# A change to a kernel

A Trainium2 kernel in Tile. Each change is traced through the code before it is run; then its result is given, and at the end why.

## The inputs

From the reference program:

~~~python
D_MODEL = 2048
BATCH = 1
SEQ = 256
DEPTH = 1
CHUNK = 64
D_MIX = D_MODEL
D_CONV = D_MIX // 2
D_SSM = D_MIX - D_CONV
CONV_WIDTH = 31
SSM_GROUP = 16
SSM_GROUPS = D_SSM // SSM_GROUP
SSM_STATE = 64
N_MEM = 256
MEM_HEADS = 4
MEM_HEAD_DIM = D_MODEL // MEM_HEADS
PEER_HEADS = 8
PEER_KEYS = 128
PEER_EXPERTS = PEER_KEYS * PEER_KEYS
PEER_DKEY = 128
PEER_HALF = PEER_DKEY // 2
PEER_TOPK = 16
PEER_BLOCK = 128
EPS = 1e-6
kernel_name = "hybrid_conv_s5_peer_memxattn"
F32 = jnp.float32
~~~

The reference program's inputs, by name, type and shape:

~~~text
x: float32 [1, 256, 2048]
mem: float32 [1, 256, 2048]
norm_mix_g: float32 [1, 2048]
w_in: float32 [1, 2048, 3072]
conv_w: float32 [1, 31, 1024]
conv_b: float32 [1, 1024]
conv_ln_g: float32 [1, 1024]
conv_ln_b: float32 [1, 1024]
ssm_lam_re: float32 [1, 64, 64]
ssm_lam_im: float32 [1, 64, 64]
ssm_log_dt: float32 [1, 64]
ssm_b_re: float32 [1, 64, 64, 16]
ssm_b_im: float32 [1, 64, 64, 16]
ssm_c_re: float32 [1, 64, 16, 64]
ssm_c_im: float32 [1, 64, 16, 64]
ssm_d: float32 [1, 1024]
ssm_glu_w: float32 [1, 1024, 1024]
grp_norm_conv_g: float32 [1, 1024]
grp_norm_ssm_g: float32 [1, 1024]
w_out: float32 [1, 2048, 2048]
norm_mem_g: float32 [1, 2048]
mem_norm_g: float32 [1, 2048]
w_q_mem: float32 [1, 2048, 2048]
w_kv_mem: float32 [1, 2048, 4096]
w_o_mem: float32 [1, 2048, 2048]
norm_ffn_g: float32 [1, 2048]
peer_w_q: float32 [1, 2048, 1024]
peer_keys: float32 [1, 8, 2, 128, 64]
peer_u: float32 [1, 16384, 2048]
peer_v: float32 [1, 16384, 2048]
final_norm_g: float32 [2048]
~~~

## The kernel

This version passes the check below. Parts that the changes do not touch are left out, as marked.

~~~python
import math
from contextlib import ExitStack
import concourse.bass as bass
import concourse.tile as tile
from concourse import mybir
from concourse.masks import make_identity
from concourse._compat import with_exitstack
F32 = mybir.dt.float32
F32R = mybir.dt.float32r
BF16 = mybir.dt.bfloat16
I32 = mybir.dt.int32
U32 = mybir.dt.uint32
AF = mybir.ActivationFunctionType
ALU = mybir.AluOpType
AX = mybir.AxisListType
PSUM = bass.MemoryType.PSUM
DRAM = bass.MemoryType.DRAM
P = 128
T = 256
NTT = T // P
D = 2048
KT = D // P
CH = 1024
CQ = CH // P
CW = 31
PAD = CW - 1
KG = 2
AHEAD = 500
S5_AHEAD = 700
NPAIR = 32
NS = 64
NH = 4
HD = D // NH
PH = 8
TOPK = 16
NSLOT = PH * TOPK
NB = 128
EPS = 1e-6
MAGIC = 12582912.0
TWO_PI_HI = 6.28125
TWO_PI_LO = 2.0 * math.pi - 6.28125
NEG = -3.0e38
GATHER_BUFS = 5
KD = 6
DU = KD * P
DG = D - DU
GROUPS = ((1, 1, 2, 2, 2), (2, 2, 2, 2))
GC = 576
GU = 64
DC = D - GC
COLS = [slice(c, min(c + 512, DC)) for c in range(0, DC, 512)]
NCH = len(COLS)
VG_BUFS = 6
VR_BUFS = 4
LRB = 4
NWHOLE = 1
POOL_M = 0
W_IN, W_K, W_V = True, True, True
TAIL_AT = 110
ROUTE_RATE = 2.9
DENSE_RATE = 1.0
BUILD_RATE = 2.9
R_X = "APAV"
R_BY = ("PAAA", "PAVPAPVA")
@with_exitstack
def trunk(ctx, tc, a, out, dbg=None):
    nc = tc.nc
    V, S, G, PE, SY = nc.vector, nc.scalar, nc.gpsimd, nc.tensor, nc.sync
    def bc(ap, shape):
        return ap.to_broadcast(shape)
    consts = ctx.enter_context(tc.tile_pool(name="consts", bufs=1))
    small = ctx.enter_context(tc.tile_pool(name="small", bufs=4))
    dram = ctx.enter_context(tc.tile_pool(name="dram", bufs=1, space=DRAM))
    ident = consts.tile([P, P], F32, name="ident")
    make_identity(nc, ident)
    ones = consts.tile([P, P], F32, name="ones")
    V.memset(ones, 1.0 / CH)
    eps_t = consts.tile([P, 1], F32, name="eps_t")
    V.memset(eps_t, EPS)
    iota = consts.tile([P, T], F32, name="iota")
    G.iota(iota.bitcast(I32), pattern=[[1, T]], base=0, channel_multiplier=0)
    V.tensor_copy(iota, iota.bitcast(I32))
    identb = consts.tile([P, P], BF16, name="identb")
    V.tensor_copy(identb, ident)
    negp = consts.tile([P, 1], F32, name="negp")
    G.iota(negp.bitcast(I32), pattern=[[0, 1]], base=0, channel_multiplier=-1)
    V.tensor_copy(negp, negp.bitcast(I32))
    h_dram = dram.tile([T, D], F32, name="h_dram")
    def split(hi, lo, src):
        S.copy(hi, src)
        V.tensor_sub(lo, src, hi.bitcast(F32))
    def row_bcast(vec):
        return bass.AP(tensor=vec.tensor, offset=vec.offset, ap=[[0, P], [1, D]])
    def rstd_of(dst, ssq, n):
        S.activation(dst, ssq, AF.Sqrt, bias=eps_t[: dst.shape[0]], scale=1.0 / n)
        V.reciprocal(dst, dst)
    def row_rstd(ssq, name):
        r = consts.tile([P, NTT], F32, name=name)
        V.tensor_reduce(r, ssq, axis=AX.X, op=ALU.add)
        rstd_of(r, r, D)
        return r
    wbx = ctx.enter_context(ExitStack())
    uctx = ctx.enter_context(ExitStack())
    with ExitStack() as wctx:
        atx = wctx.enter_context(ExitStack())
        wp = wctx.enter_context(tc.tile_pool(name="wp", bufs=3, side="right"))
        at = atx.enter_context(tc.tile_pool(name="at", bufs=1))
        psm = wctx.enter_context(tc.tile_pool(name="psm", bufs=3, space=PSUM))
        pst = wctx.enter_context(tc.tile_pool(name="pst", bufs=2, space=PSUM))
        def act_tiles(pool=None):
            pool = pool or at
            hi = [pool.tile([P, 4, T], F32R, name=f"aT_hi{j}") for j in range(KT // 4)]
            lo = [pool.tile([P, 4, T], F32R, name=f"aT_lo{j}") for j in range(KT // 4)]
            return hi, lo
        def whole_matmuls(ps, x, raw, j, begin, end, rows_out):
            for i in range(KG):
                k = (j - (KT // KG - NWHOLE)) * KG + i
                first, last = begin and i == 0, end and i == KG - 1
                if rows_out:
                    for tt in range(NTT):
                        PE.matmul(ps[tt], x[:, k, tt * P:(tt + 1) * P], raw[:, i, :], start=first, stop=last)
                else:
                    for cb in range(4):
                        PE.matmul(ps[cb // 2][:, cb % 2, :], raw[:, i, cb * P:(cb + 1) * P], x[:, k, :],
                                  start=first and cb % 2 == 0, stop=last and cb % 2 == 1, skip_group_check=True)
        def linear(x, w, c0, ncol, evac, rows_out, kt=KT, korder=None, pool_lo=False, ahead=AHEAD, whole=None):
            xh, xl = x
            js = korder or range(kt // KG)
            for n, c in enumerate(range(c0, c0 + ncol, 512)):
                ps = [psm.tile([P, 512] if rows_out else [P, 2, T], F32, name="mm", tag="mm") for _ in range(2)]
                for m, j in enumerate(js):
                    with tc.high_priority(offset=ahead):
                        raw = wp.tile([P, KG, 512], F32, name="w_raw", bufs=5)
                        SY.dma_start(raw, w[j * KG * P:(j + 1) * KG * P, c:c + 512].rearrange("(k p) c -> p k c", p=P))
                        full = whole is not None and j >= kt // KG - NWHOLE
                        if full:
                            whole_matmuls(ps, whole, raw, j, m == 0, m == len(js) - 1, rows_out)
                            continue
                        hi = wp.tile([P, KG, 512], F32R, name="w_hi")
                        lo = wp.tile([P, KG, 512], F32R, name="w_lo")
                        S.copy(hi, raw)
                        if pool_lo and m % 2 == POOL_M:
                            G.tensor_sub(raw, raw, hi.bitcast(F32))
                            S.copy(lo, raw)
                        else:
                            V.tensor_sub(lo, raw, hi.bitcast(F32))
                    for i in range(KG):
                        k = j * KG + i
                        first, last = m == 0 and i == 0, m == len(js) - 1 and i == KG - 1
                        ah, al = xh[k // 4][:, k % 4, :], xl[k // 4][:, k % 4, :]
                        if rows_out:
                            for tt in range(NTT):
                                o = ps[tt]
                                ts = slice(tt * P, (tt + 1) * P)
                                PE.matmul(o, ah[:, ts], hi[:, i, :], start=first, stop=False)
                                PE.matmul(o, ah[:, ts], lo[:, i, :], start=False, stop=False)
                                PE.matmul(o, al[:, ts], hi[:, i, :], start=False, stop=last)
                        else:
                            for cb in range(4):
                                o = ps[cb // 2][:, cb % 2, :]
                                wh = hi[:, i, cb * P:(cb + 1) * P]
                                wl = lo[:, i, cb * P:(cb + 1) * P]
                                PE.matmul(o, wh, ah, start=first and cb % 2 == 0, stop=False, skip_group_check=True)
                                PE.matmul(o, wh, al, start=False, stop=False, skip_group_check=True)
                                PE.matmul(o, wl, ah, start=False, stop=last and cb % 2 == 1, skip_group_check=True)
                for half in range(2):
                    evac(n, half, ps[half])
                yield n
        def run(g):
            for _ in g:
                pass
        h1_dram = dram.tile([P, NTT, D], F32, name="h1_dram")
        k_dram = dram.tile([P, KT, T], F32, name="k_dram")
        v_dram = dram.tile([P, NTT, D], F32, name="v_dram")
        with ExitStack() as mctx:
            rows = mctx.enter_context(tc.tile_pool(name="rows", bufs=1))
            mp = mctx.enter_context(tc.tile_pool(name="mp", bufs=1))
            s5w = mctx.enter_context(tc.tile_pool(name="s5w", bufs=2))
            psb = mctx.enter_context(tc.tile_pool(name="psb", bufs=1, space=PSUM))
            def load_norm(src, gain, name):
                ssq = consts.tile([P, NTT, 4], F32, name=f"ssq_{name}")
                x = act_tiles()
                xw = mp.tile([P, NWHOLE * KG, T], F32, name="x_whole")
                for n in range(4):
                    cs_ = slice(512 * n, 512 * n + 512)
                    xc = rows.tile([P, NTT, 512], F32, name="xc", bufs=2)
                    SY.dma_start(xc, src[:, cs_].rearrange("(t p) d -> p t d", p=P))
                    gb = rows.tile([P, 512], F32, name="gb", bufs=2)
                    SY.dma_start(gb, row_bcast(gain)[:, cs_])
                    for tt in range(NTT):
                        junk = rows.tile([P, 512], F32, name="sqj")
                        S.activation(junk, xc[:, tt, :], AF.Square, accum_out=ssq[:, tt, n:n + 1])
                    V.tensor_mul(xc, xc, bc(gb[:, None, :], [P, NTT, 512]))
                    for tt in range(NTT):
                        pt = pst.tile([P, 4, P], F32, name="pt", tag="pt")
                        for i in range(4):
                            PE.transpose(pt[:, i, :], xc[:, tt, i * P:(i + 1) * P], ident)
                        ts = slice(tt * P, (tt + 1) * P)
                        split(x[0][n][:, :, ts], x[1][n][:, :, ts], pt)
                        k0 = max(KT - NWHOLE * KG - 4 * n, 0)
# ... lines 201 to 203 left out
                r8 = small.tile([P, NTT], F32, name="r8")
                V.tensor_scalar(r8, r, float(CH), None, op0=ALU.mult)
                dg = mp.tile([P, NTT, P], F32, name="dg", bufs=1)
                pr = pst.tile([P, T], F32, name="pr", tag="pt")
                for tt in range(NTT):
                    V.tensor_scalar(dg[:, tt, :], ident, r8[:, tt:tt + 1], None, op0=ALU.mult)
                    PE.matmul(pr[:, tt * P:(tt + 1) * P], ones, dg[:, tt, :], start=tt == 0, stop=tt == 1,
                              skip_group_check=True)
                rb = mp.tile([P, T], F32, name="rstd_bc")
                V.tensor_copy(rb, pr)
                return x, xw, r, rb
            def scaled(dst, ps, rb):
                S.copy(dst, ps)
                G.tensor_mul(dst, dst, bc(rb[:, None, :], [P, 2, T]))
            xT, xW, _, rbx = load_norm(a["x"], a["norm_mix_g"], "x")
            uT = mp.tile([P, CQ, T], F32, name="uT")
            run(linear(xT, a["w_in"], 2 * CH, CH, lambda n, half, ps: V.tensor_mul(
                uT[:, 4 * n + 2 * half:4 * n + 2 * half + 2, :], ps, bc(rbx[:, None, :], [P, 2, T])), False, ahead=0))
            lamr = rows.tile([NPAIR, P], F32, name="lamr", tag="gb", bufs=2)
            SY.dma_start(lamr, a["ssm_lam_re"].rearrange("(j w) p -> j (w p)", w=2))
            lami = rows.tile([NPAIR, P], F32, name="lami", tag="gb", bufs=2)
            SY.dma_start(lami, a["ssm_lam_im"].rearrange("(j w) p -> j (w p)", w=2))
            ldt = mp.tile([NPAIR, 2], F32, name="ldt")
            SY.dma_start(ldt, a["ssm_log_dt"].rearrange("(j w) -> j w", w=2))
            dtt = mp.tile([NPAIR, 2], F32, name="dtt")
            S.activation(dtt, ldt, AF.Exp)
            pack = mp.tile([NPAIR, 4, P], F32, name="pack")
            dtb = bc(dtt[:, :, None], [NPAIR, 2, NS])
            V.tensor_copy(pack[:, 0, :], lamr)
            V.tensor_copy(pack[:, 1, :], lami)
# ... lines 234 to 237 left out
            ptp = pst.tile([P, 4, P], F32, name="pt", tag="pt")
            for i in range(4):
                PE.transpose(ptp[:, i, :NPAIR], pack[:, i, :], ident[:NPAIR, :NPAIR])
            lam = mp.tile([P, 4, NPAIR], F32, name="lam")
            V.tensor_copy(lam, ptp[:, :, :NPAIR])
            lr, li, er, ei = (lam[:, i, :] for i in range(4))
            sc = mp.tile([P, 16, NPAIR], F32, name="sc")
            def s(i):
                return sc[:, i, :]
            rad = mp.tile([P, NPAIR], F32, name="rad")
# ... lines 248 to 254 left out
            fh = mp.tile([P, NPAIR], F32R, name="fh")
            S.copy(fh, s(2))
            fl = mp.tile([P, NPAIR], F32, name="fl")
            V.tensor_sub(fl, s(2), fh.bitcast(F32))
            S.activation(s(3), s(2), AF.Sin, scale=6.283185)
            S.activation(s(4), s(2), AF.Sin, scale=math.pi)
            V.tensor_mul(s(5), s(4), s(4))
            V.tensor_scalar(s(5), s(5), -2.0, 1.0, op0=ALU.mult, op1=ALU.add)
# ... lines 263 to 278 left out
            BT = [mp.tile([P, 2, CQ, P], F32R, name=f"BT{i}") for i in range(2)]
            CT = mp.tile([P, 2, CQ, P], F32, name="CT")
            for half in range(2):
                js = slice(half * 16, half * 16 + 16)
                braw = rows.tile([P, 2, 16, 16], F32, name="braw", tag="xc", bufs=2)
                for i, nm in enumerate(("ssm_b_re", "ssm_b_im")):
                    SY.dma_start(braw[:, i], a[nm].rearrange("(j w) p h -> (w p) j h", w=2)[:, js, :])
                bbd = rows.tile([P, 2, 16, 2, 16], F32, name="bbd", tag="xc", bufs=2)
                V.memset(bbd, 0.0)
                tb = rows.tile([P, 2, 16, 16], F32, name="tb", tag="sqj")
                for i, (u, v, op) in enumerate(((cr, ci, ALU.subtract), (ci, cr, ALU.add))):
                    V.tensor_mul(tb[:, 0], braw[:, 0], bc(u[:, js, None], [P, 16, 16]))
                    V.tensor_mul(tb[:, 1], braw[:, 1], bc(v[:, js, None], [P, 16, 16]))
                    for w in range(2):
                        ws = slice(w * NS, (w + 1) * NS)
                        V.tensor_tensor(bbd[ws, i, :, w, :], tb[ws, 0], tb[ws, 1], op=op)
                for i in range(2):
                    pt = pst.tile([P, 4, P], F32, name="pt", tag="pt")
# ... lines 297 to 300 left out
            par_i = mp.tile([P, 1], I32, name="par_i")
            G.iota(par_i, pattern=[[0, 1]], base=0, channel_multiplier=1)
            V.tensor_scalar(par_i, par_i, 4, 1, op0=ALU.logical_shift_right, op1=ALU.bitwise_and)
            par = mp.tile([P, 2], F32, name="par")
            V.tensor_copy(par[:, 1:2], par_i)
            V.tensor_scalar(par[:, 0:1], par[:, 1:2], -1.0, 1.0, op0=ALU.mult, op1=ALU.add)
            for i, nm in enumerate(("ssm_c_re", "ssm_c_im")):
                craw = rows.tile([P, CQ, NS], F32, name="craw", tag="xc", bufs=2)
                SY.dma_start(craw, a[nm].rearrange("(q g) h p -> (g h) q p", q=CQ))
                cbd = rows.tile([P, CQ, 2, NS], F32, name="cbd", tag="xc", bufs=2)
# ... lines 311 to 313 left out
                for hh in range(2):
                    pt = pst.tile([P, 4, P], F32, name="pt", tag="pt")
                    for q in range(4):
                        PE.transpose(pt[:, q, :], cbd[:, hh * 4 + q].rearrange("p w s -> p (w s)"), ident)
                    S.copy(CT[:, i, hh * 4:hh * 4 + 4, :], pt)
            vecs = mp.tile([6 * CQ, P], F32, name="vecs")
            for i, nm in enumerate(("conv_b", "conv_ln_g", "conv_ln_b", "grp_norm_conv_g", "grp_norm_ssm_g",
                                    "ssm_d")):
                SY.dma_start(vecs[i * CQ:(i + 1) * CQ, :], a[nm].rearrange("(q p) -> q p", p=P))
            cw = rows.tile([CW, CH], F32, name="cw", tag="xc", bufs=2)
            SY.dma_start(cw, a["conv_w"])
            pt = pst.tile([P, 4, P], F32, name="pt", tag="pt")
            PE.transpose(pt[:, 0, :6 * CQ], vecs, ident[:6 * CQ, :6 * CQ])
            colv = mp.tile([P, 6, CQ], F32, name="colv")
            V.tensor_copy(colv.rearrange("p a q -> p (a q)"), pt[:, 0, :6 * CQ])
            cwT = mp.tile([P, CQ, CW], F32, name="cwT")
            for hh in range(2):
                pt = pst.tile([P, 4, P], F32, name="pt", tag="pt")
                for q in range(4):
                    qq = hh * 4 + q
                    PE.transpose(pt[:, q, :CW], cw[:, qq * P:(qq + 1) * P], ident[:CW, :CW])
                V.tensor_copy(cwT[:, hh * 4:hh * 4 + 4, :], pt[:, :, :CW])
            iot_c = mp.tile([P, T], F32, name="iot_c")
            V.tensor_scalar(iot_c, iota, -float(P), None, op0=ALU.add)
            cpad = mp.tile([P, CQ, PAD + T], F32, name="cpad")
            V.memset(cpad[:, :, :PAD], 0.0)
            def ev_a(n):
                return lambda _, half, ps: scaled(cpad[:, 4 * n + 2 * half:4 * n + 2 * half + 2, PAD:], ps, rbx)
            def ev_g(n):
                def f(_, half, ps):
                    sg = s5w.tile([P, 2, T], F32, name="sg", tag="sg")
                    scaled(sg, ps, rbx)
                    S.activation(sg, sg, AF.Sigmoid)
                    o = cpad[:, 4 * n + 2 * half:4 * n + 2 * half + 2, PAD:]
                    V.tensor_mul(o, o, sg)
                return f
            def s5_tables(q):
                shp = [P, 4, T]
                v = sn = s5w.tile(shp, F32, name="sn")
                w = s5w.tile(shp, F32, name="ph_w", bufs=1)
                n = cs = s5w.tile(shp, F32, name="cs")
                for i in range(4):
                    S.activation(v[:, i, :], iot_c, AF.Copy, scale=fh.bitcast(F32)[:, 4 * q + i:4 * q + i + 1])
                    S.activation(w[:, i, :], iot_c, AF.Copy, scale=fl[:, 4 * q + i:4 * q + i + 1])
                G.tensor_add(n, v, w)
                G.tensor_scalar(n, n, 1.0, MAGIC, op0=ALU.mult, op1=ALU.add)
# ... lines 360 to 362 left out
                V.tensor_scalar(v, v, 0.5, -0.5, op0=ALU.min, op1=ALU.max)
                S.activation(cs, v, AF.Sin, scale=math.pi)
                S.activation(sn, v, AF.Sin, scale=6.283185)
                S.activation(cs, cs, AF.Square, scale=math.sqrt(2.0))
                S.activation(cs, cs, AF.Copy, scale=-1.0, bias=1.0)
                return sn, cs
            def s5_body(q, tables):
                sn, cs = tables
                shp = [P, 4, T]
                zr = s5w.tile(shp, F32, name="zr", tag="s5a")
                zi = s5w.tile(shp, F32, name="zi", tag="s5b")
                t1 = s5w.tile(shp, F32, name="t1", tag="s5c", bufs=1)
                t2 = s5w.tile(shp, F32, name="t2", tag="s5d", bufs=1)
                uh, ul = (s5w.tile([P, T], F32R, name=nm, bufs=1) for nm in ("uh", "ul"))
                split(uh, ul, uT[:, q, :])
                for hh in range(2):
                    hs = slice(2 * hh, 2 * hh + 2)
                    bu = psb.tile([P, 2, 2, T], F32, name="bu")
                    for i in range(2):
                        for jj in range(2):
                            jl = 2 * hh + jj
                            ps = slice(32 * jl, 32 * jl + 32)
                            for b, x, st, sp in ((0, uh, True, False), (0, ul, False, False), (1, uh, False, True)):
                                PE.matmul(bu[:, jj, i, :], BT[b][ps, i, q, :], x[ps, :], start=st, stop=sp)
                    V.tensor_mul(zr[:, hs], bu[:, :, 0], cs[:, hs])
# ... lines 388 to 397 left out
                t3 = s5w.tile(shp, F32, name="t3", tag="s5c", bufs=1)
                t4 = s5w.tile(shp, F32, name="t4", tag="s5d", bufs=1)
# ... lines 400 to 403 left out
                yp = psb.tile([P, T], F32, name="yp")
# ... lines 405 to 411 left out
            def s5_next():
                q = s5["q"]
                if q < CQ:
                  with tc.high_priority(offset=S5_AHEAD):
                    now = s5["tables"]
                    s5["tables"] = s5_tables(q + 1) if q + 1 < CQ else None
                    s5_body(q, now)
                    s5["q"] = q + 1
# ... lines 420 to 425 left out
            def ev_k(n, half, ps):
                t = s5w.tile([P, 2, T], F32, name="kv_ev", tag="sg")
                scaled(t, ps, rbm)
                SY.dma_start(k_dram[:, 4 * n + 2 * half:4 * n + 2 * half + 2, :], t)
            def ev_v(n, tt, ps):
                t = s5w.tile([P, 512], F32, name="kv_ev", tag="sg")
                S.activation(t, ps, AF.Copy, scale=rstd_e[:, tt:tt + 1])
                SY.dma_start(v_dram[:, tt, 512 * n:512 * n + 512], t)
            for _ in linear(memT, a["w_kv_mem"], 0, D, ev_k, False, pool_lo=True, whole=memW if W_K else None):
                s5_next()
            kv_v = linear(memT, a["w_kv_mem"], D, D, ev_v, True, pool_lo=True, whole=memW if W_V else None)
            run(kv_v)
            for j in range(2):
                z = uT[:, 4 * j:4 * j + 4, :]
                S.activation(z, z, AF.Gelu_apprx_tanh)
            def chan_sum(parts):
                ps = pst.tile([P, T], F32, name="chs", tag="pt")
                for q in range(CQ):
                    PE.matmul(ps, ones, parts[q // 4][:, q % 4, :], start=q == 0, stop=q == CQ - 1)
                return ps
            def squares(src):
                out = []
                for j in range(2):
                    t = s5w.tile([P, 4, T], F32, name="sqh", tag="s5b")
                    S.activation(t, src[:, 4 * j:4 * j + 4, :], AF.Square)
                    out.append(t)
                return out
            def chan_rstd(ps):
                r = mp.tile([P, T], F32, name="ch_r", bufs=2)
                S.activation(r, ps, AF.Sqrt, bias=eps_t, scale=1.0)
                V.reciprocal(r, r)
                return r
            def group_norm(src, col, hi, lo):
                r = chan_rstd(chan_sum(squares(src)))
                for j in range(2):
                    for q in range(4 * j, 4 * j + 4):
                        V.scalar_tensor_tensor(src[:, q, :], src[:, q, :], colv[:, col, q:q + 1], r, op0=ALU.mult,
                                               op1=ALU.mult)
                    split(hi[j], lo[j], src[:, 4 * j:4 * j + 4, :])
            zs = ([s5w.tile([P, 4, T], F32R, name="zh", tag="sn") for _ in range(2)],
                  [s5w.tile([P, 4, T], F32R, name="zl", tag="cs") for _ in range(2)])
            for j in range(2):
                split(zs[0][j], zs[1][j], uT[:, 4 * j:4 * j + 4, :])
            def ev_glu(n, half, ps):
                sg = s5w.tile([P, 2, T], F32, name="sg", tag="sg")
                S.activation(sg, ps, AF.Sigmoid)
                o = uT[:, 4 * n + 2 * half:4 * n + 2 * half + 2, :]
                V.tensor_mul(o, o, sg)
# ... lines 474 to 476 left out
            def ev_half(n, tt, ps):
                t = rows.tile([P, 512], F32, name="xh", tag="xc", bufs=2)
                cs_ = slice(512 * n, 512 * n + 512)
                SY.dma_start(t, a["x"][tt * P:(tt + 1) * P, cs_])
                V.tensor_add(t, t, ps)
                SY.dma_start(h1_dram[:, tt, cs_], t)
            run(linear(yT, a["w_out"], 0, D, ev_half, True, korder=list(range(4, 8))))
            acc = mp.tile([P, CQ, T], F32, name="acc")
            for k in range(CW):
# ... lines 486 to 497 left out
            for q in range(CQ):
                S.activation(acc[:, q, :], acc[:, q, :], AF.Silu, bias=colv[:, 2, q:q + 1],
                             scale=colv[:, 1, q:q + 1])
            group_norm(acc, 3, yT[0][:2], yT[1][:2])
        at2 = wctx.enter_context(tc.tile_pool(name="at2", bufs=1, side="right", reuse_waits="tile"))
        psa = wctx.enter_context(tc.tile_pool(name="psa", bufs=2, space=PSUM))
        with ExitStack() as actx:
            ap_ = actx.enter_context(tc.tile_pool(name="ap", bufs=1, reuse_waits="tile"))
            h = ap_.tile([P, NTT, D], F32, name="h")
            for n in range(4):
                SY.dma_start(h[:, :, 512 * n:512 * n + 512], h1_dram[:, :, 512 * n:512 * n + 512])
            def gained(x, gain, ssq, spill=None):
                gbs = {}
                def ev(n, tt, ps):
                    cs_ = slice(512 * n, 512 * n + 512)
                    if tt == 0:
                        gbs[n] = ap_.tile([P, 512], F32, name="gb", bufs=2)
# ... lines 515 to 517 left out
                    hg = ap_.tile([P, 512], F32, name="hg", bufs=3)
# ... lines 519 to 524 left out
                    junk = ap_.tile([P, 512], F32, name="sqj")
                    S.activation(junk, o, AF.Square, accum_out=ssq[:, tt, n:n + 1])
                    pt = pst.tile([P, 4, P], F32, name="pt", tag="pt")
                    for i in range(4):
                        PE.transpose(pt[:, i, :], hg[:, i * P:(i + 1) * P], ident)
                    ts = slice(tt * P, (tt + 1) * P)
                    split(x[0][n][:, :, ts], x[1][n][:, :, ts], pt)
                return ev
            ssq_m = consts.tile([P, NTT, 4], F32, name="ssq_m")
            hT = act_tiles(at2)
            ev_h = gained(hT, a["norm_mem_g"], ssq_m)
            run(linear(yT, a["w_out"], 0, D, ev_h, True, korder=list(range(4))))
            rstd_m = row_rstd(ssq_m, "rstd_m")
            isc = 1.0 / math.sqrt(HD)
# ... lines 539 to 542 left out
            def hi_lo(shape, name):
                return [ap_.tile(shape, F32R, name=f"{name}{i}", bufs=1) for i in range(2)]
            def ev_q(hd, half, ps):
                if half == 0:
                    kT = hi_lo([P, 4, T], "kT")
                    vN = hi_lo([P, NTT, HD], "vN")
                    for x, src in ((kT, k_dram[:, 4 * hd:4 * hd + 4, :]), (vN, v_dram[:, :, hd * HD:(hd + 1) * HD])):
                        raw = ap_.tile(list(src.shape), F32, name="kv_raw", bufs=2)
                        SY.dma_start(raw, src)
                        split(*x, raw)
                    qTs[hd] = hi_lo([P, 4, T], "qT"), kT, vN
                qT, kT, vN = qTs[hd]
                split(qT[0][:, 2 * half:2 * half + 2, :], qT[1][:, 2 * half:2 * half + 2, :], ps)
                if half == 0:
                    return
                pT = hi_lo([P, NTT, T], "pT")
                for lt in range(NTT):
                    ls = slice(lt * P, (lt + 1) * P)
                    ss = psa.tile([P, T], F32, name="ss")
                    for k in range(4):
                        for x, y in terms:
                            PE.matmul(ss, qT[x][:, k, ls], kT[y][:, k, :], start=k == 0 and x + y == 0,
                                      stop=k == 3 and x == 1)
                    st = small.tile([P, 4], F32, name="sm_st")
                    V.reduce_max(st[:, 0:1], ss, axis=AX.X)
                    V.tensor_scalar(st[:, 1:2], st[:, 0:1], rstd_m[:, lt:lt + 1], -1.0, op0=ALU.mult, op1=ALU.mult)
                    e = ap_.tile([P, T], F32, name="e", bufs=2)
                    S.activation(e, ss, AF.Exp, bias=st[:, 1:2], scale=rstd_m[:, lt:lt + 1], accum_out=st[:, 2:3])
                    V.reciprocal(st[:, 3:4], st[:, 2:3])
                    V.tensor_scalar(e, e, st[:, 3:4], None, op0=ALU.mult)
                    pt = pst.tile([P, NTT, P], F32, name="ppt", tag="pt")
                    for mt in range(NTT):
                        PE.transpose(pt[:, mt, :], e[:, mt * P:(mt + 1) * P], ident)
                    split(pT[0][:, :, ls], pT[1][:, :, ls], pt)
                for d2 in range(2):
                    po = psa.tile([P, 2, T], F32, name="po", tag="ss")
                    for di in range(2):
                        d0 = (2 * d2 + di) * P
                        for mt in range(NTT):
                            for x, y in terms:
                                PE.matmul(po[:, di, :], vN[x][:, mt, d0:d0 + P], pT[y][:, mt, :],
                                          start=mt == 0 and di == 0 and x + y == 0,
                                          stop=mt == NTT - 1 and di == 1 and x == 1, skip_group_check=True)
                    split(oT[0][hd][:, 2 * d2:2 * d2 + 2, :], oT[1][hd][:, 2 * d2:2 * d2 + 2, :], po)
            kraw = ap_.tile([P, PH, 2, NS], F32, name="kraw")
            for hh in range(PH):
                SY.dma_start(kraw[:, hh], a["peer_keys"][hh].rearrange("s n k -> n s k"))
            kbd = at2.tile([P, PH, 2, P], F32, name="kbd")
            V.memset(kbd, 0.0)
            for g in range(2):
                pt = pst.tile([P, 4, P], F32, name="pt", tag="pt")
                for i in range(4):
                    PE.transpose(pt[:, i, :], kraw[:, 4 * g + i].rearrange("n s k -> n (s k)"), ident)
                V.tensor_copy(kbd[:NS, 4 * g:4 * g + 4, 0, :], pt[:NS])
                V.tensor_copy(kbd[NS:, 4 * g:4 * g + 4, 1, :], pt[NS:])
            run(linear(hT, a["w_q_mem"], 0, D, ev_q, False))
            ssq_f = consts.tile([P, NTT, 4], F32, name="ssq_f")
            fT = act_tiles(at2)
            hg_dram = dram.tile([P, NTT, D], F32, name="hg_dram")
            run(linear(oT, a["w_o_mem"], 0, D, gained(fT, a["norm_ffn_g"], ssq_f, hg_dram), True))
            rstd_f = row_rstd(ssq_f, "rstd_f")
        atx.close()
        ffn = wctx.enter_context(tc.tile_pool(name="ffn", bufs=1, side="right"))
        wb_p = wbx.enter_context(tc.tile_pool(name="wb_p", bufs=1))
        WB = wb_p.tile([P, NB, P], F32, name="WB")
        spare = [NB * P]
        def host(n):
            spare[0] -= n
            return WB.rearrange("p b t -> p (b t)")[:, spare[0]:spare[0] + n]
        rt = uctx.enter_context(tc.tile_pool(name="rt", bufs=1))
        up = uctx.enter_context(tc.tile_pool(name="up", bufs=1))
        gp = uctx.enter_context(tc.tile_pool(name="gp", bufs=GATHER_BUFS))
        hnF = up.tile([P, NTT, DG], F32, name="hnF")
        hnT = up.tile([P, KD, T], F32, name="hnT")
        eqs = [host(2 * TOPK * TOPK) for _ in range(2)]
        cands = host(2 * TOPK * TOPK)
        top_r = [host(n * PH * TOPK) for n in (2, 2, 2, 1, 2, 2)]
        sco = [host(PH * 2 * P).rearrange("p (h s n) -> p h s n", h=PH, s=2) for _ in range(NTT)][::-1]
        free_blocks = spare[0] // P
        def ev_pq(n, half, ps):
            qp = ffn.tile([P, 2, T], F32, name="qp", bufs=2)
            S.copy(qp, ps)
            hh = 4 * n + 2 * half
            for tt in range(NTT):
                ss = psa.tile([P, 2, 2 * P], F32, name="ss")
                for i in range(2):
                    PE.matmul(ss[:, i, :], qp[:, i, tt * P:(tt + 1) * P], kbd[:, hh + i].rearrange("p s n -> p (s n)"),
                              start=i == 0, stop=i == 1, skip_group_check=True)
                S.activation(sco[tt][:, hh:hh + 2].rearrange("p h s n -> p h (s n)"), ss, AF.Copy,
                             scale=rstd_f[:, tt:tt + 1])
        run(linear(fT, a["peer_w_q"], 0, PH * P, ev_pq, False))
        r8 = small.tile([P, NTT], F32, name="r8")
        V.tensor_scalar(r8, rstd_f, float(CH), None, op0=ALU.mult)
        dg = ffn.tile([P, NTT, P], F32, name="dg")
        pr = pst.tile([P, T], F32, name="pr", tag="pt")
        for tt in range(NTT):
            V.tensor_scalar(dg[:, tt, :], ident, r8[:, tt:tt + 1], None, op0=ALU.mult)
            PE.matmul(pr[:, tt * P:(tt + 1) * P], ones, dg[:, tt, :], start=tt == 0, stop=tt == 1,
                      skip_group_check=True)
        rbf = ffn.tile([P, T], F32, name="rbf")
        S.copy(rbf, pr)
        for n in range((KD + 3) // 4):
            w = min(KD - 4 * n, 4)
            o = hnT[:, 4 * n:4 * n + w, :]
            G.tensor_add(o, fT[0][n].bitcast(F32)[:, :w, :], fT[1][n].bitcast(F32)[:, :w, :])
            G.tensor_mul(o, o, bc(rbf[:, None, :], [P, w, T]))
        for tt in range(NTT):
            part = hnF[:, tt, :]
            SY.dma_start(part, hg_dram[:, tt, DU:])
            S.activation(part, part, AF.Copy, scale=rstd_f[:, tt:tt + 1])
    class Route:
        def __init__(self, tt):
            self.tt = tt
            self.mx, self.ix, self.ixf = (x.rearrange("p (h s k) -> p h s k", h=PH, s=2) for x in top_r[:3])
            self.pos = top_r[3].rearrange("p (h k) -> p h k", h=PH).bitcast(U32)
            self.ab, self.abf = (x.rearrange("p (s h k) -> p s h k", s=2, h=PH) for x in top_r[4:])
            self.ix, self.ab = self.ix.bitcast(U32), self.ab.bitcast(U32)
            self.tm = rt.tile([P, PH, TOPK], F32, name="tm", bufs=2)
            self.II = rt.tile([P, 2, PH, TOPK], F32, name="II", bufs=2)
            self.idx = rt.tile([P, PH, TOPK], I32, name="idx", bufs=2)
            self.uidx = rt.tile([P, PH, TOPK], I32, name="uidx", bufs=2)
            self.act = rt.tile([P, NSLOT], F32, name="act", bufs=2)
        def top16(self, vals, m16, i16):
            V.max(m16[:, 0:8], vals)
            yield
            V.max_index(i16[:, 0:8], m16[:, 0:8], vals)
            yield
            V.match_replace(vals, m16[:, 0:8], vals, NEG)
            yield
            V.max(m16[:, 8:16], vals)
            yield
            V.max_index(i16[:, 8:16], m16[:, 8:16], vals)
            yield
        def heads(self, g):
            start = sum(GROUPS[self.tt][:g])
            return start, GROUPS[self.tt][g]
        def group(self, g):
            h0, GH = self.heads(g)
            hs = slice(h0, h0 + GH)
            mx, ix, ixf, ab, abf, II, pos = self.mx, self.ix, self.ixf, self.ab, self.abf, self.II, self.pos
            for hh in range(h0, h0 + GH):
                for sd in range(2):
                    yield from self.top16(sco[self.tt][:, hh, sd, :], mx[:, hh, sd, :], ix[:, hh, sd, :])
            V.tensor_copy(ixf[:, hs], ix[:, hs])
            cand = cands[:, :GH * TOPK * TOPK].rearrange("p (h c) -> p h c", h=GH)
            for i in range(GH):
                hh = h0 + i
                shp = [P, TOPK, TOPK]
                V.tensor_tensor(cand[:, i, :].rearrange("p (x y) -> p x y", x=TOPK),
                                bc(mx[:, hh, 0, :, None], shp), bc(mx[:, hh, 1, None, :], shp), op=ALU.add)
                yield
                yield from self.top16(cand[:, i, :], self.tm[:, hh, :], pos[:, hh, :])
            V.tensor_scalar(ab[:, 0, hs], pos[:, hs], 4, None, op0=ALU.logical_shift_right)
            V.tensor_scalar(ab[:, 1, hs], pos[:, hs], 15, None, op0=ALU.bitwise_and)
            V.tensor_copy(abf[:, :, hs], ab[:, :, hs])
            for sd in range(2):
                eq = eqs[sd][:, :GH * TOPK * TOPK].rearrange("p (h k x) -> p h k x", h=GH, k=TOPK)
                shp = [P, GH * TOPK, TOPK]
                V.tensor_tensor(eq.rearrange("p h k x -> p (h k) x"),
                                bc(abf[:, sd, hs].rearrange("p h k -> p (h k)")[:, :, None], shp),
                                bc(iota[:, None, :TOPK], shp), op=ALU.is_equal)
                yield
                G.tensor_mul(eq, eq, bc(ixf[:, hs, sd, None, :], [P, GH, TOPK, TOPK]))
                yield
                V.tensor_reduce(II[:, sd, hs], eq, axis=AX.X, op=ALU.add)
                yield
            V.scalar_tensor_tensor(self.idx[:, hs], II[:, 0, hs], float(P), II[:, 1, hs], op0=ALU.mult, op1=ALU.add)
            V.tensor_scalar(self.uidx[:, hs], self.idx[:, hs], float(D // GU), float(DU // GU), op0=ALU.mult,
                            op1=ALU.add)
        def gates(self):
            gate = rt.tile([P, PH, TOPK], F32, name="gate")
            gs = rt.tile([P, 2, PH], F32, name="gs")
            V.tensor_sub(gate, self.tm, bc(self.tm[:, :, 0:1], [P, PH, TOPK]))
            S.activation(gate, gate, AF.Exp)
            yield
            V.tensor_reduce(gs[:, 0], gate, axis=AX.X, op=ALU.add)
            V.reciprocal(gs[:, 1], gs[:, 0])
            V.tensor_mul(gate, gate, bc(gs[:, 1, :, None], [P, PH, TOPK]))
            V.tensor_scalar(vidx[self.tt], self.idx.rearrange("p h k -> p (h k)"), float(D // GU), float(DC // GU),
                            op0=ALU.mult, op1=ALU.add)
            self.i2b = rt.tile([P, NSLOT], BF16, name="i2b", bufs=2)
            S.copy(self.i2b, self.II[:, 1].rearrange("p h k -> p (h k)"))
            yield
            pt = psu.tile([P, 3, P], F32, name="ptc", tag="pw")
# ... lines 727 to 729 left out
            self.tr = lr_p.tile([P, 3, P], F32, name="tr", bufs=2)
            S.copy(self.tr, pt)
            self.cT = lr_p.tile([P, P], F32, name="cT", bufs=2)
            self.dn = lr_p.tile([P, P], F32, name="dn", bufs=2)
            yield
        def act_rows(self):
            pt = psu.tile([P, P], F32, name="ptc", tag="pw")
            PE.transpose(pt, self.act, ident)
            self.aT = lr_p.tile([P, P], F32, name="aT", bufs=2)
            S.copy(self.aT, pt)
        def weigh(self, ts):
            dn = self.dn[:, ts]
            V.tensor_add(dn, dn, self.aT[:, ts])
            S.activation(dn, dn, AF.Gelu_apprx_tanh)
            V.tensor_mul(self.cT[:, ts], dn, self.tr[:, 0, ts])
        def coefs(self):
            pt = psu.tile([P, P], F32, name="ptc", tag="pw")
            PE.transpose(pt, self.cT, ident)
            S.copy(coef[self.tt], pt)
        def dots(self, g, each):
            table = a["peer_u"].rearrange("e (q c) -> (e q) c", c=GU)
            h0, GH = self.heads(g)
            for hh in range(h0, h0 + GH):
                for k in range(TOPK):
                    u = gp.tile([P, DG], F32, name="u")
                    G.indirect_dma_start(out=u, out_offset=None, in_=table,
                                         in_offset=bass.IndirectOffsetOnAxis(ap=self.uidx[:, hh, k:k + 1], axis=0))
                    j = hh * TOPK + k
                    V.scalar_tensor_tensor(u, u, 1.0, hnF[:, self.tt, :], op0=ALU.mult, op1=ALU.mult,
                                           accum_out=self.act[:, j:j + 1])
                    each()
    coef = [consts.tile([P, NSLOT], F32, name=f"coef{tt}") for tt in range(NTT)]
    vidx = [consts.tile([P, NSLOT], I32, name=f"vidx{tt}") for tt in range(NTT)]
    wa_p = ctx.enter_context(tc.tile_pool(name="wa_p", bufs=1, side="right", reuse_waits="tile"))
    lr_x = ctx.enter_context(ExitStack())
    lr_p = lr_x.enter_context(tc.tile_pool(name="lr_p", bufs=LRB, side="right", reuse_waits="tile"))
    psx = ctx.enter_context(ExitStack())
    psu = psx.enter_context(tc.tile_pool(name="psu", bufs=2, space=PSUM))
    W = [wa_p.tile([P, NB, P], F32, name="WA"), WB]
    def dense():
        for b in range(NB):
            if b == free_blocks - free_blocks % 2:
                run(routing)
            raw = lr_p.tile([P, DU], F32, name="raw", bufs=4)
            SY.dma_start(raw, a["peer_u"][b * P:(b + 1) * P, :DU])
            pt = psu.tile([P, KD, P], F32, name="ut")
            for k in range(KD):
                PE.transpose(pt[:, k, :], raw[:, k * P:(k + 1) * P], ident)
            ut = lr_p.tile([P, KD, P], F32, name="ut", bufs=2)
            S.copy(ut, pt)
            if b % 2 == 0:
                ps = psu.tile([P, 2, T], F32, name="sy")
            for k in range(KD):
                PE.matmul(ps[:, b % 2, :], ut[:, k, :], hnT[:, k, :], start=k == 0 and b % 2 == 0,
                          stop=k == KD - 1 and b % 2 == 1, skip_group_check=True)
            if b % 2:
                for tt in range(NTT):
                    S.copy(W[tt][:, b - 1:b + 1, :], ps[:, :, tt * P:(tt + 1) * P])
            yield
    def one_hot(R, i1T, t, by):
        if by == "P":
            G.tensor_scalar(R, iota[:, :P], i1T[:, t:t + 1], 1.0, op0=ALU.is_equal, op1=ALU.mult)
        elif by == "A":
            S.activation(R, iota[:, :P], AF.Abs, bias=i1T[:, t:t + 1], scale=-1.0)
            S.activation(R, R, AF.Relu, bias=1.0, scale=-1.0)
        else:
            V.tensor_scalar(R, iota[:, :P], i1T[:, t:t + 1], None, op0=ALU.is_equal)
    def extract(route, g):
        R = lr_p.tile([P, 4, P], F32, name="R", tag="raw", bufs=4)
        pb = psu.tile([P, 4, P], F32, name="pb", tag="ut")
        for i in range(4):
            PE.matmul(pb[:, i, :], bc(identb[:, 4 * g + i:4 * g + i + 1], [P, P]), route.i2b, start=i == 0, stop=i == 3,
                      skip_group_check=True)
            one_hot(R[:, i, :], route.tr[:, 1], 4 * g + i, R_X[i])
        yield
        E = lr_p.tile([P, 4, P], F32, name="E", tag="ut", bufs=2)
        S.activation(E, pb, AF.Abs, bias=negp[:, 0:1], scale=1.0)
        S.activation(E, E, AF.Relu, bias=1.0, scale=-1.0)
        yield
        y = psu.tile([P, 4, P], F32, name="y", tag="sy")
        for i in range(4):
            PE.matmul(y[:, i, :], E[:, i, :], W[route.tt][:, :, 4 * g + i], start=i == 0, stop=i == 3,
                      skip_group_check=True)
        yield
        for i in range(4):
            junk = lr_p.tile([P, P], BF16, name="junk", bufs=1)
# ... lines 816 to 819 left out
    def build(route, g, R=None, by=None):
        i1T, i2T = route.tr[:, 1], route.tr[:, 2]
        if by:
            R = lr_p.tile([P, 4, P], F32, name="R", tag="raw", bufs=4)
        pw = psu.tile([P, 4, P], F32, name="pw")
        for i in range(4):
            t = 4 * g + i
            L = lr_p.tile([P, P], F32, name="L")
            if by:
                one_hot(R[:, i, :], i1T, t, by[t % len(by)])
            V.tensor_scalar(L, iota[:, :P], i2T[:, t:t + 1], route.cT[:, t:t + 1], op0=ALU.is_equal, op1=ALU.mult)
            PE.matmul(pw[:, i, :], L, R[:, i, :], start=i == 0, stop=i == 3, skip_group_check=True)
            if i % 2:
                yield
# ... lines 834 to 836 left out
    def route_all():
        for tt in range(NTT):
            if tt:
                routes[tt] = Route(tt)
            for g in range(len(GROUPS[tt])):
                yield from routes[tt].group(g)
                ready.add((tt, g))
    class Pace:
        def __init__(self, gen, rate):
            self.gen, self.rate, self.due = gen, rate, 0.0
        def __call__(self):
            self.due += self.rate
            while self.due >= 1.0:
                self.due -= 1.0
                next(self.gen, None)
    def settle():
# ... lines 853 to 857 left out
        for g in range(P // 4):
            R = yield from extract(r, g)
            r.weigh(slice(4 * g, 4 * g + 4))
            if last:
                yield from build(r, *last)
# ... lines 863 to 873 left out
    dense_gen = dense()
    paces = (Pace(routing, ROUTE_RATE), Pace(dense_gen, DENSE_RATE))
    def each_a():
        for p in paces:
            p()
# ... lines 879 to 882 left out
    settling = settle()
    pace = Pace(settling, BUILD_RATE)
    for g in range(len(GROUPS[1])):
        while (1, g) not in ready:
# ... lines 887 to 890 left out
    routes[1].act_rows()
    routes[1].weigh(slice(0, P))
    for g in range(P // 4):
        run(build(routes[1], g, by=R_BY[1]))
    routes[1].coefs()
    uctx.close()
    vraw_p = ctx.enter_context(tc.tile_pool(name="vraw_p", bufs=VR_BUFS, reuse_waits="tile"))
    psx.close()
    lr_x.close()
    pacc_a = ctx.enter_context(tc.tile_pool(name="pacc_a", bufs=1, space=PSUM, reuse_waits="tile"))
    vs = ctx.enter_context(tc.tile_pool(name="vs", bufs=2, reuse_waits="tile"))
    vg = ctx.enter_context(tc.tile_pool(name="vg", bufs=VG_BUFS, reuse_waits="tile"))
    pacc_b = ctx.enter_context(tc.tile_pool(name="pacc_b", bufs=1, space=PSUM, reuse_waits="tile"))
    acc = [p.tile([P, NCH, 512], F32, name="acc") for p in (pacc_a, pacc_b)]
    accg = [vs.tile([P, GC], F32, name=f"accg{tt}", bufs=1) for tt in range(NTT)]
    for tt in range(NTT):
        SY.dma_start(accg[tt], h_dram[tt * P:(tt + 1) * P, DC:])
    def gathered():
        table = a["peer_v"].rearrange("e (q c) -> (e q) c", c=GU)
        for tt in range(NTT):
            for j in range(NSLOT):
                v = vg.tile([P, GC], F32, name="v")
                G.indirect_dma_start(out=v, out_offset=None, in_=table,
                                     in_offset=bass.IndirectOffsetOnAxis(ap=vidx[tt][:, j:j + 1], axis=0))
                V.scalar_tensor_tensor(accg[tt], v, coef[tt][:, j:j + 1], accg[tt], op0=ALU.mult, op1=ALU.add)
                yield
    def used(tt, i):
        b = 8 + i * (D // P)
        return W[tt][:, b:b + D // P, :].rearrange("p b t -> p (b t)")
    h3, sq = ([used(tt, i) for tt in range(NTT)] for i in range(2))
    gF = used(0, 2)
    def load_tail():
        SY.dma_start(gF, row_bcast(a["final_norm_g"]))
        for tt in range(NTT):
            SY.dma_start(h3[tt][:, :DC], h_dram[tt * P:(tt + 1) * P, :DC])
    gathering = gathered()
    done = 0
    for b in range(NB):
        if b == TAIL_AT:
            load_tail()
        wh = vs.tile([P, NTT, P], F32R, name="wh")
        wl = vs.tile([P, NTT, P], F32R, name="wl")
        for tt in range(NTT):
            split(wh[:, tt, :], wl[:, tt, :], W[tt][:, b, :])
        vr = vraw_p.tile([P, DC], F32, name="vr")
        SY.dma_start(vr, a["peer_v"][b * P:(b + 1) * P, :DC])
        vh = vs.tile([P, DC], F32R, name="vh")
        vl = vs.tile([P, DC], F32R, name="vl")
        split(vh, vl, vr)
        for tt in range(NTT):
# ... lines 941 to 948 left out
    for tt in range(NTT):
        st = small.tile([P, NCH + 3], F32, name="rms_st")
# ... lines 951 to 958 left out
        rstd_of(st[:, NCH + 2:NCH + 3], st[:, NCH + 1:NCH + 2], D)
        for c, cs_ in enumerate([slice(DC, D)] + COLS):
            if c % 2:
                S.activation(sq[tt][:, cs_], h3[tt][:, cs_], AF.Copy, scale=st[:, NCH + 2:NCH + 3])
            else:
                V.tensor_scalar(sq[tt][:, cs_], h3[tt][:, cs_], st[:, NCH + 2:NCH + 3], None, op0=ALU.mult)
            SY.dma_start(out[tt * P:(tt + 1) * P, cs_], sq[tt][:, cs_])
_SHAPES = {
    "x": (T, D), "mem": (T, D), "norm_mix_g": (D,), "w_in": (D, 3 * CH), "conv_w": (CW, CH), "conv_b": (CH,),
    "conv_ln_g": (CH,), "conv_ln_b": (CH,), "ssm_lam_re": (64, NS), "ssm_lam_im": (64, NS), "ssm_log_dt": (64,),
    "ssm_b_re": (64, NS, 16), "ssm_b_im": (64, NS, 16), "ssm_c_re": (64, 16, NS), "ssm_c_im": (64, 16, NS),
    "ssm_d": (CH,), "ssm_glu_w": (CH, CH), "grp_norm_conv_g": (CH,), "grp_norm_ssm_g": (CH,), "w_out": (D, D),
    "norm_mem_g": (D,), "mem_norm_g": (D,), "w_q_mem": (D, D), "w_kv_mem": (D, 2 * D), "w_o_mem": (D, D),
    "norm_ffn_g": (D,), "peer_w_q": (D, PH * P), "peer_keys": (PH, 2, P, NS), "peer_u": (P * P, D),
    "peer_v": (P * P, D), "final_norm_g": (D,),
}
def kernel(**inputs):
# ... lines 976 to 980 left out
    for name, shape in _SHAPES.items():
        arr = np.ascontiguousarray(inputs[name]).reshape(shape)
        arrays[f"in_{name}"] = arr
        aps[name] = nc.dram_tensor(f"in_{name}", shape, F32, kind="ExternalInput").ap()
    out = nc.dram_tensor("out_0", (T, D), F32, kind="ExternalOutput").ap()
    with tile.TileContext(nc, schedule_with_timeline_sim=True) as tc:
        trunk(tc, aps, out)
    r = run_bass_kernel_spmd(nc, [arrays], core_ids=[0])
    return r.results[0]["out_0"].reshape(1, T, D)
~~~

## The check

Each version is built for the chip and then run in the instruction-level simulator with its race detector on. The run must end, and the outputs must be finite and agree with the reference within bounds. A version can fail by a data race, a semaphore race, a deadlock, NaN or inf, wrong values, a read of memory that it has not written, or a refusal by the build. The simulator fills memory that was never written with NaN and refuses most reads of bytes that still belong to an earlier tile. Tile gives a tile its slot at its first write; tiles of one tag take their slots in the order in which the code first writes them, while other ready work may be reordered; a deadlock over slots is found when the kernel is built. The race detector takes semaphore waits and drains, with what follows from them, as order. Queue order serves between TensorE's matmuls and transposes, except in the row-tile case below; on another engine it does not order a compute instruction's write after an earlier compute instruction's read, whatever the distance. It also counts as data races, when nothing orders them, two engines on one PSUM bank and 32-partition quadrant, reads included; two matmuls from different row tiles of one tiling mode into one bank and quadrant; and two Pool instructions in which different Q7 cores both read or both write the same 16 partitions, the cores being counted from each operand's start partition. A wait on an engine's compute instruction covers its earlier compute instructions. Most reads of SBUF or PSUM bytes last written under another tensor's name are refused, padding included.

## Change 1, to the kernel above

~~~diff
--- before.py
+++ after.py
@@ -41,7 +41,7 @@
 TWO_PI_LO = 2.0 * math.pi - 6.28125
 NEG = -3.0e38
 GATHER_BUFS = 5
-KD = 6
+KD = 4
 DU = KD * P
 DG = D - DU
 GROUPS = ((1, 1, 2, 2, 2), (2, 2, 2, 2))
@@ -58,8 +58,8 @@
 W_IN, W_K, W_V = True, True, True
 TAIL_AT = 110
 ROUTE_RATE = 2.9
-DENSE_RATE = 1.0
-BUILD_RATE = 2.9
+DENSE_RATE = 1.3
+BUILD_RATE = 3.5
 R_X = "APAV"
 R_BY = ("PAAA", "PAVPAPVA")
 @with_exitstack
@@ -587,14 +587,12 @@
             kraw = ap_.tile([P, PH, 2, NS], F32, name="kraw")
             for hh in range(PH):
                 SY.dma_start(kraw[:, hh], a["peer_keys"][hh].rearrange("s n k -> n s k"))
-            kbd = at2.tile([P, PH, 2, P], F32, name="kbd")
-            V.memset(kbd, 0.0)
+            kT8 = at2.tile([P, PH, P], F32, name="kT8")
             for g in range(2):
                 pt = pst.tile([P, 4, P], F32, name="pt", tag="pt")
                 for i in range(4):
                     PE.transpose(pt[:, i, :], kraw[:, 4 * g + i].rearrange("n s k -> n (s k)"), ident)
-                V.tensor_copy(kbd[:NS, 4 * g:4 * g + 4, 0, :], pt[:NS])
-                V.tensor_copy(kbd[NS:, 4 * g:4 * g + 4, 1, :], pt[NS:])
+                V.tensor_copy(kT8[:, 4 * g:4 * g + 4, :], pt)
             run(linear(hT, a["w_q_mem"], 0, D, ev_q, False))
             ssq_f = consts.tile([P, NTT, 4], F32, name="ssq_f")
             fT = act_tiles(at2)
@@ -624,22 +622,24 @@
             S.copy(qp, ps)
             hh = 4 * n + 2 * half
             for tt in range(NTT):
-                ss = psa.tile([P, 2, 2 * P], F32, name="ss")
+                ss = psa.tile([P, 2, 2, P], F32, name="ss")
                 for i in range(2):
-                    PE.matmul(ss[:, i, :], qp[:, i, tt * P:(tt + 1) * P], kbd[:, hh + i].rearrange("p s n -> p (s n)"),
-                              start=i == 0, stop=i == 1, skip_group_check=True)
-                S.activation(sco[tt][:, hh:hh + 2].rearrange("p h s n -> p h (s n)"), ss, AF.Copy,
+                    for sd in range(2):
+                        ks = slice(sd * NS, sd * NS + NS)
+                        PE.matmul(ss[:, i, sd, :], qp[ks, i, tt * P:(tt + 1) * P], kT8[ks, hh + i, :],
+                                  start=i + sd == 0, stop=i + sd == 2, skip_group_check=True)
+                S.activation(sco[tt][:, hh:hh + 2], ss, AF.Copy,
                              scale=rstd_f[:, tt:tt + 1])
         run(linear(fT, a["peer_w_q"], 0, PH * P, ev_pq, False))
         r8 = small.tile([P, NTT], F32, name="r8")
         V.tensor_scalar(r8, rstd_f, float(CH), None, op0=ALU.mult)
-        dg = ffn.tile([P, NTT, P], F32, name="dg")
+        dg = ffn.tile([P, NTT, P], F32, name="dg", tag="rbf")
         pr = pst.tile([P, T], F32, name="pr", tag="pt")
         for tt in range(NTT):
             V.tensor_scalar(dg[:, tt, :], ident, r8[:, tt:tt + 1], None, op0=ALU.mult)
             PE.matmul(pr[:, tt * P:(tt + 1) * P], ones, dg[:, tt, :], start=tt == 0, stop=tt == 1,
                       skip_group_check=True)
-        rbf = ffn.tile([P, T], F32, name="rbf")
+        rbf = ffn.tile([P, T], F32, name="rbf", tag="qp", bufs=2)
         S.copy(rbf, pr)
         for n in range((KD + 3) // 4):
             w = min(KD - 4 * n, 4)
~~~

### Trace

1. The diff, hunk by hunk.
- `KD` 6 → 4: `DU` = 512, `DG` = 1536; touches `hnT`, `hnF`, `u`, `raw`, `ut` (SBUF and PSUM tag), `uidx`.
- `DENSE_RATE` 1.3, `BUILD_RATE` 3.5: the pace of `dense_gen` and `settling`.
- `kbd` [P,8,2,128] with its memset becomes `kT8` [P,8,128] in `at2`.
- The two half copies become one copy `pt` → `kT8`.
- `ev_pq`: `ss` becomes [P,2,2,128] in `psa`, tag "ss"; four matmuls with operands at partitions 0-63 and 64-127; the activation writes `sco` as a 4-D view.
- `dg` takes tag "rbf" in `ffn`.
- `rbf` takes tag "qp", bufs=2, in `ffn`.

2. `KD` = 4, shapes and indices. `raw` is [P,512], filled from `peer_u[..., :512]`. `pt` "ut" is [P,4,128] fp32 = 2048 B, one bank (before: 3072 B, two banks). `psu` holds tags "ut", "sy", "pw" at two slots of one bank each = 6 banks of 8. The `pb` of `extract` is [P,4,128] under "ut", the same size; `R` under "raw" and `E` under "ut" are 2048 B, equal to the new sizes. The `hnT` loop runs `(4+3)//4` = 1 trip, w = 4, and covers k = 0..3, exactly what `dense` reads. `uidx` = idx·32 + 8; the last expert gives row 16383·32+8, and 1536/64 = 24 rows end at row 524288, the size of the table. Columns 512..2047 match `hg_dram[:, tt, DU:]`. The dot product is still split into [0,512) and [512,2048) without gap or overlap.

3. Space. `u` grows from 5120 B to 6144 B, five slots: +5120 B. `hnF` grows 2·256·4 = +2048 B. `hnT` shrinks 2048 B, `kT8` saves 4096 B against `kbd`, `raw` saves 4·1024 B and `ut` 2·1024 B, and `ffn` loses one 1024 B tag. The pools have different lifetimes and the total cannot be formed from the printed lines. The net for `up` plus `gp` is +5120 B, against savings of 5120 B in the early phase and 6144 B in the later one. A refusal for space is possible but has little support.

4. Rates. Does a faster `dense_gen` overwrite the hosted part of `WB` before routing ends? `spare` = 16384 − 3·512 − 11·128 − 2·2048 = 9344, so `free_blocks` = 73 and the guard is b = 72: `run(routing)` drains the generator before blocks 72 and up are written. That line is independent of the rate. At 1.3 per call the 128 blocks are traced after 99 calls; `next(self.gen, None)` tolerates an exhausted generator. A re-entry into `routing` does not arise in the printed lines: `each_a` calls the two paces in turn. The body of `settle` and the driving loops are left out, so the effect of 3.5 cannot be followed further.

5. `kT8`: written before read? `kraw[:, h]` is [n, s, k]; the transpose of "n (s k)" puts (s,k) on partitions and n on the free axis. `V.tensor_copy(kT8[:, 4g:4g+4, :], pt)` for g = 0, 1 writes heads 0..7 on all 128 partitions. No byte is left unwritten, so the memset has no duty left. The copy is VectorE reading one PSUM input, which is legal, and Tile makes it wait for the transposes.

6. `ev_pq`, values. Trip n = 0, half = 0, tt = 0: hh = 0. The matmuls in order:
- i=0, sd=0: `qp[0:64]`, `kT8[0:64, 0]` → `ss` columns 0-127, start set.
- i=0, sd=1: `qp[64:128]`, `kT8[64:128, 0]` → columns 128-255.
- i=1, sd=0: partitions 0-63, head 1 → columns 256-383.
- i=1, sd=1: partitions 64-127 → columns 384-511, stop set.

The last trip, n = 1, half = 1, has hh = 6 and reads heads 6 and 7, inside `kT8`. `ss` is 512 fp32 = 2048 B, one bank. The Trainium skill, "PSUM — Partial Sum Buffer", states that the first flag clears the written-bits of the whole bank on the written quadrants, and that later matmuls overwrite where the bit is clear. Each column range is written once, so in program order the four results are right. The sum over 64 partitions equals the block-diagonal product of the old code, and the layout (h, s, n) matches `sco[tt][:, hh:hh+2]`. Both operands start on the same partition, 0 or 64, a legal tile row.

7. `ev_pq`, order on the bank. The contraction is now 64, so sd=0 runs in the row tile at row 0 and sd=1 in the row tile at row 64, both in one tiling mode (64 rows, 128 columns). Each output has M = 128 tokens and covers all four quadrants. All four outputs lie in the single bank of `ss`. Is anything placed between the sd=0 and sd=1 matmuls? They are consecutive `PE.matmul` calls; the second reads `qp` and `kT8`, both already complete for the first, and writes other columns of the same tile. No other engine touches `ss` until the `S.activation` after all four. The Trainium skill, "PSUM — Partial Sum Buffer", states that different row tiles cannot access one bank at the same time, that software must synchronise them, and that such writes raise a collision or give wrong sums. The Trainium skill, "TensorE: Matmul & The Clock Gate", states that matmuls in distinct row groups run concurrently, a few ns apart. Tile gives two TensorE instructions queue order only, and the check excludes queue order across row tiles. The old code used the full 128 rows, one tile. The first pair, i=0 with sd=0 and sd=1, is thus an unordered pair of row-tile writes into one bank and quadrant, on every schedule.

8. Does the passing code contradict this? `s5_body` also uses row tiles: `bu` is [P,2,2,256], and `jj` selects both the row tile (32·jl) and a 2048 B half, so each row tile of one `bu` has its own bank. That code keeps apart what the new `ss` joins, and the finding of step 7 stands.

9. Tags in `ffn`. `dg` is now alone under tag "rbf", since `rbf` moves to "qp". "qp" has two slots of 2048 B; four `qp` tiles are written (n = 0, 1 × half = 0, 1), then `rbf` (1024 B) as the fifth. It needs the release of the third `qp`, whose readers are the score matmuls, which depend on nothing from `rbf`. `S.copy(rbf, pr)` writes all 256 columns that `G.tensor_mul` reads. No slot cycle forms and no stale byte is read.

10. Weighing. The indices, the written-bits, `kT8` and the tag moves close on printed lines. A refusal for space (step 3) or a slot cycle from the rates in unprinted lines (step 4) would come at build time, but both are only possible. The row-tile conflict of step 7 is certain on every schedule and is met at the first `ev_pq` call, before any later effect of `KD` or the rates. The forecast is a data race on the PSUM bank of `ss`.

Verdict before the run: it fails with a data race (chance of passing: 5 in 100).

### Result

The version failed with a data race.

~~~text
PsumBankConflict: PSUM bank conflict (core 0): PE WRITE(ss_7970) and the earlier PE WRITE(ss_7970) both use PSUM bank 5, partitions 0-31, and nothing orders them: the earlier instruction is PE instruction #4813 and engine PE is only synchronized with PE instructions through #4803. PSUM collision: two Tensor Engine matmuls from different row tiles (stationary operands at SBUF partitions 0 and 64, tiling mode 64x128) write the same PSUM bank quadrant (partitions 0-127 and 0-127) without ordering. The PE array runs different row tiles of one tiling mode concurrently; on trn2 this is NRT error 1004 (PSUM_COLLISION) at 4 or more fp32 columns per matmul and silently wrong sums at 1-2 columns.
Prior Instruction I-7971 :  PE Matmult wait:S[Activation_49]>=535 out=[dt.float32@ss_7970_set:[[512, 128], [1, 128]]] in=[dt.float32@kT8_5609_set:[[1024, 64], [1, 128]], dt.float32@qp_7968_set:[[512, 64], [1, 128]]] start_tensor_calc=True stop_tensor_calc=False tile_size=(64, 128) tile_position=(0, 0) 
Current Instruction I-7972 :  PE Matmult out=[dt.float32@ss_7970_set+128:[[512, 128], [1, 128]]] in=[dt.float32@kT8_5609_set+65536:[[1024, 64], [1, 128]], dt.float32@qp_7968_set+32768:[[512, 64], [1, 128]]] start_tensor_calc=False stop_tensor_calc=False tile_size=(64, 128) tile_position=(64, 0) 
~~~

## Trying a fix

Step 7 found this fault: instructions I-7971 and I-7972 are the `sd` 0 and 1 matmuls, at SBUF partitions 0 and 64, both writing `ss_7970` in bank 5. A repair must give each row tile its own bank; tag "ss" already has two.

~~~diff
--- before.py
+++ after.py
@@ -623,12 +623,12 @@
             hh = 4 * n + 2 * half
             for tt in range(NTT):
-                ss = psa.tile([P, 2, 2, P], F32, name="ss")
-                for i in range(2):
-                    for sd in range(2):
-                        ks = slice(sd * NS, sd * NS + NS)
-                        PE.matmul(ss[:, i, sd, :], qp[ks, i, tt * P:(tt + 1) * P], kT8[ks, hh + i, :],
-                                  start=i + sd == 0, stop=i + sd == 2, skip_group_check=True)
-                S.activation(sco[tt][:, hh:hh + 2], ss, AF.Copy,
-                             scale=rstd_f[:, tt:tt + 1])
+                for sd in range(2):
+                    ks = slice(sd * NS, sd * NS + NS)
+                    ss = psa.tile([P, 2, P], F32, name="ss")
+                    for i in range(2):
+                        PE.matmul(ss[:, i, :], qp[ks, i, tt * P:(tt + 1) * P], kT8[ks, hh + i, :],
+                                  start=i == 0, stop=i == 1, skip_group_check=True)
+                    S.activation(sco[tt][:, hh:hh + 2, sd, :], ss, AF.Copy,
+                                 scale=rstd_f[:, tt:tt + 1])
         run(linear(fT, a["peer_w_q"], 0, PH * P, ev_pq, False))
         r8 = small.tile([P, NTT], F32, name="r8")
~~~

Each `ss` now receives one row tile, and two live tiles never share a bank. A reused slot waits for the activation, which itself waited for the earlier matmuls, so tiles of different `sd` are ordered there too. The pool keeps two slots, and no SBUF is added. The unpatched version had already been built. The remaining risk is a hidden later fault, in the left-out spill to `hg_dram` or in `settle` at its new rate. Chance of passing: 85 in 100.

The patched version passed the check.

The run confirms that a separate `ss` tile for each `sd` removes the conflict, and no second fault showed; the patched version was not run on a chip. The patch cures the fault. Separate banks were not the only repair, as the word "must" in the try has it: a wait between the two row tiles would also have ordered them. The patch gives up the single `S.activation` per `tt`, now two, and one `tt` fills both slots of `psa`, where two `tt` could hold one each. The smaller `KD`, the rates and the tag moves passed together, so none is proven alone.

## Why change 1 failed

The rule that decides is on the PSUM page cited in step 7: different row tiles may not write one bank at the same time, and software must order them. Disjoint columns do not help. Before the change, `kbd` kept the contraction at all 128 partitions, a single row tile, where queue order serves. The fault is real on a chip too: at 128 columns per matmul that page reports the collision error, status 1004.

The trace in hindsight. Step 7 decided it, naming the very pair that the run reported. Step 4 says that the body of `settle` and the driving loops are left out, though five lines of that body and the heads `for g in range(len(GROUPS[1])):` and `while (1, g) not in ready:` are printed.

The first result already settles the two build-time doubts: the kernel was built and simulated, so neither the space refusal of step 3 nor a slot cycle from the rates of step 4 arose. The trace named no second fault, and the patched version keeps `KD` = 4, the rates, `kT8` and the tag moves of steps 2, 4, 5 and 9.

Step 4 rested in part on the left-out lines of `settle` and of the driving loops, step 3 on a total that could not be formed, and both said so. Step 8 covers the row tiles inside one `bu` only.

To carry over. When a change splits a 128-partition contraction into slices that start at different partitions, list the row tile and the PSUM bank of each matmul; two row tiles of one tiling mode that write one bank and quadrant conflict when nothing orders them, even on disjoint columns; separate PSUM banks, or a wait or an explicit drain between them, cure that.
